# A change to a kernel

A Trainium2 kernel in raw Bass. Each change is traced through the code before it is run; then its result is given, and at the end why.

## The inputs

From the reference program:

~~~python
D_MODEL = 1024
BATCH = 1
SEQ = 256
DEPTH = 1
CHUNK = 64
Q_BLOCK = 128
ATT_HEADS = 8
ATT_HEAD_DIM = 64
ATT_WIDTH = ATT_HEADS * ATT_HEAD_DIM
IDX_HEADS = 8
IDX_DIM = 64
TOPK_MAX = 256
REL_BUCKETS = 32
REL_MAX_DIST = 1024
CONV_CH = 512
CONV_WIDTH = 31
N_BRANCH = 2
PEER_HEADS = 8
N_KEYS = 128
N_EXPERTS = N_KEYS * N_KEYS
PEER_QDIM = 256
PEER_HALF = PEER_QDIM // 2
PEER_TOPK = 16
PEER_TOKEN_BLOCK = 128
PLE_DIM = 256
EPS = 1e-6
IN_WIDTHS = (ATT_WIDTH, ATT_WIDTH, ATT_WIDTH, IDX_HEADS * IDX_DIM, IDX_DIM, IDX_HEADS, 2 * CONV_CH, N_BRANCH * D_MODEL)
IN_TOTAL = 3 * ATT_WIDTH + IDX_HEADS * IDX_DIM + IDX_DIM + IDX_HEADS + 2 * CONV_CH + N_BRANCH * D_MODEL
CTX_LEN = 256
GRID_W = 64
D_MIX = D_MODEL
D_CONV = D_MIX // 2
D_RWKV = D_MIX - D_CONV
RWKV_HEAD = 64
RWKV_HEADS = D_RWKV // RWKV_HEAD
W_LORA = 64
A_LORA = 64
G_LORA = 128
N_DIR = 2
D_FF = ((8 * D_MODEL // 3 + 127) // 128) * 128
PROJ = 3 * D_CONV + 3 * D_RWKV + W_LORA + A_LORA + G_LORA
def setup_inputs(seed=0):
    out = dict(first_inputs(seed))
    for name, value in second_inputs(seed + 1).items():
        if name != "x":
            out[name + "_2"] = value
    return out
def setup_inputs(seed=0):
    import zlib
    import numpy as np
    out = dict(_drawn_inputs(seed))
    spreads = {}
    factors = {'rel_bias': 3.026,
     'b_gate': 5.868,
     'q_norm_g': 3.935,
     'k_norm_g': 4.287,
     'conv_ln_b': 3.869,
     'ple_norm_g': 6.212,
     'ctx_2': 8.0,
     'c_ctx_2': 8.0,
     'ada_b_2': 4.541,
     'rw_w0_2': 3.631,
     'rw_w_up_2': 8.0,
     'rw_a0_2': 2.868,
     'rw_k_k_2': 24.172,
     'rw_k_a_2': 8.0,
     'rw_ln_g_2': 5.931,
     'rw_ln_b_2': 64.0,
     'ffn_conv_b_2': 40.77,
     'norm2_g_2': 3.113}
    for name, (base, spread) in spreads.items():
        noise = np.random.default_rng([zlib.crc32(name.encode()), seed]).standard_normal(out[name].shape)
        drawn = base * np.exp(spread * noise) if base else spread * noise
        out[name] = __import__('jax').numpy.asarray(drawn.astype(out[name].dtype))
    for name, factor in factors.items():
        out[name] = (out[name] * factor).astype(out[name].dtype)
    return out
~~~

## The kernel

This version passes the check below. Parts that the changes do not touch are left out, as marked.

~~~python
from contextlib import ExitStack
import math
import numpy as np
import concourse.bass as bass
from concourse import mybir
F32 = mybir.dt.float32
U32 = mybir.dt.uint32
ALU = mybir.AluOpType
ACT = mybir.ActivationFunctionType
AX_X = mybir.AxisListType.X
P = 128
T = 256
TB = T // P
D = 1024
DC = D // P
AH = 8
# ... lines 17 to 23 left out
PH, NK, PK = 8, 128, 16
NSEL = PH * PK
# ... lines 26 to 29 left out
GW = 64
GR = T // GW
CH = 64
NCH = T // CH
RC = 512 // P
# ... lines 35 to 39 left out
RING = 6
WSLOTS = 2
# ... lines 42 to 142 left out
def build(nc, dram, out_dram):
# ... lines 144 to 147 left out
    with ExitStack() as ctx:
        sems = {}
        def S(name):
            if name not in sems:
                sems[name] = ctx.enter_context(nc.semaphore(name))
            return sems[name]
# ... lines 154 to 157 left out
        class Steps:
            def __init__(self, eng, name):
                self.eng, self.sem, self.n = eng, S(name), 0
            def run(self, ins):
                ins.then_inc(self.sem, 1)
# ... lines 163 to 172 left out
        xres = sb("xres", [P, TB, D])
        actT = sb("actT", [P, DC, T])
        normed = sb("normed", [P, TB, D])
        stat = sb("stat", [P, 64])
        arena = sb("arena", [P, ARENA])
# ... lines 178 to 184 left out
        AUX = whole(ctx.enter_context(nc.psum_tensor("aux", [P, 4, 512], F32)), [P, 4, 512])
# ... lines 186 to 188 left out
            def take(self, n, dt=F32):
                a = arena[:, self.at:self.at + n]
                self.at += n
                assert self.at <= ARENA, self.at
                return a if dt == F32 else a.bitcast(dt)
# ... lines 194 to 205 left out
        toep = r.take(AH * T).rearrange("p (s t) -> p s t", s=AH)
        toepf = r.take(AH * T)
# ... lines 208 to 212 left out
        wi = r.take(TB * AH).rearrange("p (b n) -> p b n", b=TB)
        qk = r.take(4 * AW).rearrange("p (g n) -> p g n", g=4)
        qksq = r.take(4 * AW).rearrange("p (g n) -> p g n", g=4)
        qks = r.take(4 * AH)
# ... lines 217 to 219 left out
        smax = r.take(AH)
        ssum = r.take(AH)
        relu = qksq.rearrange("p g n -> p (g n)")
        prT = qk.rearrange("p g n -> p (g n)").rearrange("p (i t) -> p i t", i=16)
        biasm = r.take(AH * T)
        hbias = biasm[0:AH, 0:3 * P]
        onehot = biasm[0:REL_BUCKETS, 3 * P:6 * P]
        relb = biasm[0:REL_BUCKETS, 6 * P:6 * P + AH]
        assert r.at <= ARENA - 3072
        r = Region()
        eidx = r.take(TB * NSEL, U32).rearrange("p (b n) -> p b n", b=TB)
        gate = r.take(TB * NSEL).rearrange("p (b n) -> p b n", b=TB)
        dots = r.take(8).rearrange("p (g n) -> p g n", g=2)
# ... lines 233 to 239 stand in the diff
        carry = r.take(512)
        onemka = r.take(RC)
        loraup = r.take(2 * 512).rearrange("p (d n) -> p d n", d=2)
        gatebc = r.take(2 * D).rearrange("p (g n) -> p g n", g=2)
# ... lines 244 to 251 left out
        gbc = r.take(D)
# ... lines 253 to 261 left out
        tsc = r.take(NSEL).rearrange("p (g n) -> p g n", g=PH)
        tpos = r.take(NSEL, U32).rearrange("p (g n) -> p g n", g=PH)
        tposf = r.take(NSEL).rearrange("p (g n) -> p g n", g=PH)
        eq = r.take(PK * NCAND).rearrange("p (g n) -> p g n", g=PK)
        eif = r.take(NSEL)
# ... lines 267 to 309 left out
            def take(self, n, dt=F32):
                if self.at < after_rows < self.at + n:
                    self.at = hold
                return Region.take(self, n, dt)
# ... lines 314 to 317 left out
        gup = r.take(512)
# ... lines 319 to 325 left out
        fgbc = r.take(D)
        assert r.at <= after_rows
        r = Region(after_mod)
        pT = r.take(512).rearrange("p (k t) -> p k t", k=2)
# ... lines 330 to 338 left out
        x_back.lora, x_back.pc, x_back.MT, x_back.N = x_m.lora, x_m.pc, x_m.MT, x_m.N
# ... lines 340 to 349 left out
        ctok = Region(after_mod + 1024).take(TB * D).rearrange("p (b n) -> p b n", b=TB)
        cnormed = ctx_m.N.rearrange("p d q c n -> p (d q c n)").rearrange("p (b n) -> p b n", b=TB)
# ... lines 352 to 360 left out
        def sp_weights(sp):
            for i, (name, width, parts) in enumerate(tiles):
# ... lines 363 to 369 left out
                for view, kc, at, n in parts:
                    dst = ring[:, i % WSLOTS, 0:kc * width].rearrange("p (k n) -> p k n", n=width)
                    sp.dma_start(dst[:, :, at:at + n], view).then_inc(S(f"landed{i % WSLOTS}"), 16)
                if i == 0:
                    sp.dma_start(const[:, CONST_HEAD:], dram["const"][:, CONST_HEAD:]).then_inc(S("const_rest"), 16)
# ... lines 375 to 402 left out
        def freed(name):
            return S(f"freed{tile_at[name] % 2}")
        def feat(ps, n=4):
# ... lines 406 to 411 stand in the diff
        def act_norm(act, tag, src, dst, col, ready=(), gain=False):
            blocks = TB if tag == "n6" else 1
            for b in range(blocks):
                for name, v in ready:
                    act.wait_ge(S(name), v if blocks == 1 else b + 1)
                nc.scalar.activation(dst[:, b, :], src[:, b, :], ACT.Square,
                                     accum_out=stat[:, col + b:col + b + 1]).then_inc(S("norm_squares"), 1)
            act.wait_ge(S("norm_squares"), so_far(tag, TB, TB))
            nc.scalar.activation(stat[:, col + 2:col + 4], stat[:, col:col + 2], ACT.Sqrt, scale=1.0 / D,
                                 bias=K("eps")).then_inc(S("norm_root"), 1)
            if not gain:
                act.wait_ge(S("norm_recip"), so_far(tag, 1, 1))
                nc.scalar.activation(dst[:, 0, :], src[:, 0, :], ACT.Copy,
                                     scale=stat[:, col + 4:col + 5]).then_inc(S("normed_ok"), 1)
        def dve_norm(dve, steps, tag, src, dst, col, gain=None, ready=()):
            if tag != "n6":
                for name, v in ready:
                    dve.wait_ge(S(name), v)
                nc.vector.tensor_tensor_reduce(dst[:, 1, :], src[:, 1, :], src[:, 1, :], 1.0, 0.0, ALU.mult, ALU.add,
                                               stat[:, col + 1:col + 2]).then_inc(S("norm_squares"), 1)
            dve.wait_ge(S("norm_root"), so_far(tag, 1, 1))
            nc.vector.reciprocal(stat[:, col + 4:col + 6], stat[:, col + 2:col + 4]).then_inc(S("norm_recip"), 1)
            dve.wait_ge(S("norm_recip"), so_far(tag, 1, 1))
            for b in range(TB) if gain is not None else (1,):
                r_ = stat[:, col + 4 + b:col + 5 + b]
                if gain is None:
                    ins = nc.vector.tensor_scalar(dst[:, b, :], src[:, b, :], r_, None, ALU.mult)
                else:
                    ins = nc.vector.scalar_tensor_tensor(dst[:, b, :], src[:, b, :], r_, gain, ALU.mult, ALU.mult)
                ins.then_inc(S("normed_ok"), 1)
        def pe_turn(pe, tag, src, banks, ready=()):
            pe.wait_ge(S("normed_ok"), so_far(tag, TB, TB))
            for name, v in ready:
# ... lines 445 to 457 left out
        def copy_turned(eng, tag, banks, gain, shift, dst, odd):
            for i in range(odd, DC // 2, 2):
                eng.wait_ge(S("turn_pe"), so_far(tag, DC // 2, i + 1))
                for c in (2 * i, 2 * i + 1):
                    ps = banks[i % len(banks)][:, (c % 2) * T:(c % 2 + 1) * T]
                    g = gain(c) if gain else 1.0
                    if odd:
                        if shift:
                            ins = nc.vector.tensor_scalar(dst[:, c, :], ps, g, shift(c), ALU.mult, ALU.add)
                        else:
                            ins = nc.vector.tensor_scalar(dst[:, c, :], ps, g, None, ALU.mult)
                    else:
                        ins = nc.scalar.activation(dst[:, c, :], ps, ACT.Identity, scale=g,
                                                   bias=shift(c) if shift else 0.0)
                ins.then_inc(S("turn_dve" if odd else "turn_act"), 1)
# ... lines 473 to 476 left out
        HEAD = [2 * (s % 4) + s // 4 for s in range(AH)]
        def part_of(s):
            return slice(64 * (s // 4), 64 * (s // 4) + 64), s % 4
        def pe_project(pe):
            pe.wait_ge(S("const_in"), 16)
            pe.wait_ge(S("rel_in"), 32)
            nc.tensor.matmul(AUX[0:AH, 0, 0:3 * P], relb, onehot, start=True, stop=True).then_inc(S("rel_pe"), 1)
            pe_turn(pe, "n1", normed, aux, ready=[("rel_cp", 1)])
# ... lines 485 to 495 left out
            for b in range(TB):
                for k in range(DC):
                    mm = nc.tensor.matmul(out[:, 512 + b * AH:512 + (b + 1) * AH], actT[:, k, b * P:(b + 1) * P],
# ... lines 499 to 505 stand in the diff
            mm.then_inc(S("toep_pe"), 1)
            pe.wait_ge(S("qk_n"), 1)
            pe.wait_ge(S("toep_cp"), 1)
# ... lines 509 to 534 left out
            for b in range(TB):
# ... lines 536 to 541 left out
                for s_ in range(AH):
# ... lines 543 to 574 left out
        def act_first(act):
# ... lines 576 to 579 left out
            nc.scalar.copy(hbias, AUX[0:AH, 0, 0:3 * P]).then_inc(S("rel_cp"), 1)
# ... lines 581 to 596 left out
            nc.scalar.copy(wi, out[:, 512:512 + TB * AH].rearrange("p (b n) -> p b n", b=TB)).then_inc(freed("kiwi"), 1)
# ... lines 598 to 609 left out
            def gates_of(i):
                ps = feat(product(act, f"gate{i}"))
                for c in range(4):
                    ins = nc.scalar.activation(gates[:, 4 * i + c, :], ps[:, c, :], ACT.Sigmoid,
                                               bias=C("b_gate", 4 * i + c))
                ins.then_inc(freed(f"gate{i}"), 1)
# ... lines 616 to 635 left out
        def dve_first(dve, st):
# ... lines 637 to 646 left out
            for j in range(TAPS):
                for c in range(CC):
                    w = C("conv_w", c * TAPS + j)
                    src = upad[:, c, j:j + T]
# ... lines 651 to 663 left out
            nc.vector.tensor_tensor(qk4, qk4, bc(qks, P, 4 * AH, HD), ALU.mult).then_inc(S("qk_n"), 1)
# ... lines 665 to 667 left out
            for b in range(TB):
# ... lines 669 to 673 left out
                for s_ in range(1, AH):
                    w = wi[:, b, HEAD[s_]:HEAD[s_] + 1]
                    ins = nc.vector.scalar_tensor_tensor(score[:, 0:n], logit[:, s_, 0:n], w, score[:, 0:n],
# ... lines 677 to 679 left out
                ins.then_inc(S("ix_score"), 1)
# ... lines 681 to 684 left out
                for i in range(TOPK // 8):
                    src = score[:, 0:n] if i == 0 else work[:, b, 0:n]
# ... lines 687 to 697 left out
            for b in range(TB):
# ... lines 699 to 709 left out
                nc.vector.tensor_tensor(logit[:, :, 0:n], logit[:, :, 0:n], bc(smax, P, AH, n),
# ... lines 711 to 714 left out
                nc.vector.tensor_tensor(logit[:, :, 0:n], logit[:, :, 0:n], bc(ssum, P, AH, n),
# ... lines 716 to 730 left out
        bias8 = biasm.rearrange("p (s t) -> p s t", s=AH)
        def add_product(dve, name, tag):
            for i in range(2):
                dst = xres[:, :, 512 * i:512 * (i + 1)]
                nc.vector.tensor_tensor(dst, toks(product(dve, f"{name}{i}")), dst, ALU.add).then_inc(
# ... lines 736 to 739 left out
        def sp_start(sp):
            sp.dma_start(xres, dram["x"].rearrange("(b p) d -> p b d", p=P)).then_inc(S("x_in"), 16)
            sp.dma_start(const[:, 0:CONST_HEAD], dram["const"][:, 0:CONST_HEAD]).then_inc(S("const_in"), 16)
            sp.dma_start(small[:, :], dram["small"]).then_inc(S("small_in"), 16)
        def pool_first(pool):
# ... lines 745 to 754 stand in the diff
        GROUP = RING // 2
        TURNS, REST = divmod(NSEL, RING)
        GROUPS = 2 * TURNS + 1
        SUMS = AUX[:, 0:2, :]
        assert 0 < REST <= GROUP
        ON_PE = 2
        assert GROUP == ON_PE + 1 and REST == ON_PE
        def pe_summed(b, t, g):
            return t * (2 * ON_PE) + (GROUPS * b + g) * ON_PE
        def dve_added(b, t, g):
            return t * 2 + ((GROUPS - 1) * b + g)
        def turn_slots(b, t, first=0, count=RING):
            for k in range(first, first + count):
                n = NSEL * b + k
                yield k, n % RING, t * RING + n, t + n // RING + 1
        QUARTERS = 4
# ... lines 771 to 773 left out
        def pe_queries(pe):
            pe_turn(pe, "n2", normed, aux)
            turned(pe, "n2")
            pe.wait_ge(S("keys_in"), 16)
            for i in range(QUARTERS + 1):
                if i < QUARTERS:
# ... lines 780 to 803 left out
        def act_select(act, b, quarter):
# ... lines 805 to 807 left out
            act.wait_ge(S("gate_sub"), QUARTERS * b + quarter + 1)
# ... lines 809 to 826 left out
        def dve_select(dve, st, b, quarter):
# ... lines 828 to 891 left out
            nc.vector.tensor_copy(eidx[:, b, es], eif[:, es]).then_inc(S("eidx_ok"), 1)
# ... lines 893 to 896 left out
            st.link(nc.vector.tensor_reduce(gsum[:, hs], tsc[:, hs], AX_X, ALU.add))
            st.link(nc.vector.reciprocal(gsum[:, hs], gsum[:, hs]))
            nc.vector.tensor_tensor(gate[:, b, es].rearrange("p (h k) -> p h k", h=n_h), tsc[:, hs],
# ... lines 900 to 910 stand in the diff
                    g, j = divmod(k, GROUP)
                    if j == ON_PE:
# ... lines 913 to 927 stand in the diff
            nc.vector.tensor_tensor(acts[:, g, 0:count], gelu[:, g, 0:count],
                                    gate[:, b, bass.ds(t * RING + g * GROUP, count)], ALU.mult).then_inc(S("acts_ok"), 1)
            if count == GROUP:
                dve.wait_ge(S("acts_ok"), t * 2 + (GROUPS * b + g + 1))
# ... lines 932 to 938 stand in the diff
            nc.scalar.activation(gelu[:, g, 0:count], dots[:, g, 0:count], ACT.Gelu_apprx_tanh).then_inc(S("gelu_ok"), 1)
            act.wait_ge(S("acts_ok"), t * 2 + (GROUPS * b + g + 1))
            for k, pos, n, filled in turn_slots(b, t, g * GROUP, count):
                j = k - g * GROUP
                if j < ON_PE:
                    nc.scalar.activation(diag[:, pos, :], K("ident"), ACT.Copy,
                                         scale=acts[:, g, j:j + 1]).then_inc(S("diag_ok"), 1)
        def pe_group(pe, b, t, g, count):
            for k, pos, n, filled in turn_slots(b, t, g * GROUP, count):
                j = k - g * GROUP
# ... lines 949 to 958 stand in the diff
            while first < last:
                t, g = divmod(first, 2)
                if t == TURNS:
                    group(eng, b, t, 0, REST)
                    first += 1
                elif g or t == 0 or last - first < 4:
                    group(eng, b, t, g, GROUP)
                    first += 1
                else:
                    end = min(last // 2, TURNS)
                    with eng.Fori(t, end) as i:
                        group(eng, b, i, 0, GROUP)
                        group(eng, b, i, 1, GROUP)
# ... lines 972 to 979 left out
        def dve_rows_out(dve, b):
            dve.wait_ge(S("row_used"), pe_summed(b + 1, 0, 0))
            dve.wait_ge(S("row_added"), dve_added(b, TURNS, 0))
            nc.vector.tensor_tensor(xres[:, b, :], xres[:, b, :], SUMS.rearrange("p i n -> p (i n)"),
                                    ALU.add).then_inc(S("sums_read"), 1)
        def act_ple(act):
            act_norm(act, "n3", xres, normed, 16, ready=[("sums_read", TB)])
# ... lines 987 to 990 left out
        def dve_ple(dve, st):
            dve_norm(dve, st, "n3", xres, normed, 16, ready=[("sums_read", TB)])
            copy_turned(dve, "n3", aux, lambda c: C("ple_g", c), None, actT, 1)
            for i in range(2):
# ... lines 995 to 997 left out
                nc.vector.tensor_tensor(xres[:, :, cols], xres[:, :, cols], sgate[:, :, cols],
                                        ALU.add).then_inc(S("ple_ok"), 1)
        def pe_ple(pe):
            pe_turn(pe, "n3", normed, aux, ready=[("sums_read", TB)])
            turned(pe, "n3")
            for i in range(2):
# ... lines 1004 to 1010 stand in the diff
                    freed(f"ple_proj{i}"), 1)
            yield
# ... lines 1013 to 1019 stand in the diff
        FEAT_TILES = (0, 1, 2, 3, 6, 7, 8, 9)
        GATE_TILES = (4, 5, 10, 11)
        MOD_STEP = 6
        MOD_PIECES = 1 + len(FEAT_TILES) * DC // MOD_STEP
        GATE_PIECES = 2 + len(GATE_TILES) * DC // MOD_STEP
# ... lines 1025 to 1031 stand in the diff
        def pe_modulation(pe):
            pe.wait_ge(S("silu_c"), 1)
            wait_freed(pe, "peer_q2")
            wait_freed(pe, "peer_q3")
            n = 0
            for at, i in enumerate(FEAT_TILES):
                w, _ = pe_tile(pe, f"ada{i}", buffer=False)
                h, s_ = divmod(at, 4)
# ... lines 1040 to 1070 left out
        def dve_mod_turn(dve, st):
            yield
            dve.wait_ge(S("modt_ok"), 2)
            for half in range(2):
                dst = modT[:, 16 * half:16 * half + 16, :]
                st.run(nc.vector.tensor_tensor(dst, dst, bc(C("ada_b", 24 * half, 16), P, 16, 2), ALU.add))
            st.settle()
            for g, first, n, gain in NORMS.values():
                ins = nc.vector.scalar_tensor_tensor(scaleT[:, g, :], modT[:, first + DC:first + 2 * DC, n], 1.0,
                                                     C(gain, 0, DC), ALU.add, ALU.mult)
            ins.then_inc(S("mod_ok"), 1)
            st.link(nc.vector.tensor_scalar(onemka, C("k_a", 0, RC), -1.0, 1.0, ALU.mult, ALU.add))
            dve.wait_ge(S("mod_ok"), 1)
# ... lines 1084 to 1095 stand in the diff
        def act_gate_in(act):
            for g, at in enumerate((2 * D, 5 * D)):
                act.dma_start(gatebc[:, g, :], dram["ada_b"][at:at + D].partition_broadcast(P)).then_inc(
                    S("gatebc_in"), 16)
# ... lines 1100 to 1114 left out
        def dve_gates(dve, st):
# ... lines 1116 to 1120 left out
            for piece in range(GATE_PIECES - 1):
                for at, i in enumerate(GATE_TILES):
                    if (DC * (at + 1) - 1) // MOD_STEP != piece:
                        continue
                    dst = gatebc[:, at // 2, 512 * (at % 2):512 * (at % 2 + 1)]
                    nc.vector.tensor_tensor(dst, dst, product(dve, f"ada{i}")[:, 0:512], ALU.add).then_inc(
# ... lines 1127 to 1141 left out
        class Solve:
# ... lines 1143 to 1147 left out
            def wait(self, who, g, pair, event):
                ev = self.events[who]
                self.eng.wait_ge(self.sem(who, g), pair * len(ev) + ev.index(event) + 1)
# ... lines 1151 to 1200 left out
        def wait_solves(pe, m, pair):
            for g in range(2):
                for who in ("dve", "act"):
# ... lines 1204 to 1210 stand in the diff
            elif m.apart:
                pe.wait_ge(S(t + "tok_a"), 2)
                pe.wait_ge(S(t + "tok_b"), 1)
            else:
                wait_solves(pe, m, 1)
            for h in range(2):
                for c in range(RC):
                    mm = nc.tensor.matmul(m.wide[h][:, c * T:(c + 1) * T], loraup[64 * h:64 * h + 64, d, c * P:(c + 1) * P],
                                          m.lora[64 * h:64 * h + 64, 0, :], start=True, stop=True)
# ... lines 1220 to 1227 left out
            for i, (src, buf) in enumerate(((m.alpha, 0), (m.b, 1), (m.kd, 0))):
                if i == 2:
                    pe.wait_ge(S(t + "tok_a"), 2 * d + 1)
                for j in range(TB):
                    for c in range(RC):
                        mm = nc.tensor.transpose(m.wide[buf][:, j * 512 + c * P:j * 512 + (c + 1) * P],
                                                 src[:, c, j * P:(j + 1) * P], K("ident"))
# ... lines 1235 to 1238 left out
        def act_direction(act, m, t, d):
# ... lines 1240 to 1243 left out
            for h, (dst, bias) in enumerate(((m.L, "w0"), (m.b, "a0"))):
# ... lines 1245 to 1247 left out
                for c in range(RC):
                    ins = nc.scalar.activation(dst[:, c, :], feat(m.wide[h])[:, c, :], ACT.Sigmoid, bias=C(bias, RC * d + c))
                ins.then_inc(S(t + "sig"), 1)
            act.wait_ge(S(t + "sig"), 2 * d + 2)
            for c in range(RC):
                ins = nc.scalar.activation(m.kd[:, c, :], m.b[:, c, :], ACT.Identity, scale=C("k_a", c),
                                           bias=onemka[:, c:c + 1])
            ins.then_inc(S(t + "kd"), 1)
# ... lines 1256 to 1261 left out
            for dst, src, factor in exps:
                nc.scalar.activation(dst, src, ACT.Exp, scale=factor).then_inc(S(t + "exp"), 1)
# ... lines 1264 to 1266 left out
            for i, dst in ((1, m.atok), (3, m.ktok)):
                act.wait_ge(S(t + "tok_pe"), 3 * d + i)
                nc.scalar.copy(dst, toks(m.wide[0])).then_inc(S(t + "tok_a"), 1)
                yield
        def dve_direction(dve, st, m, t, d):
# ... lines 1272 to 1284 left out
            ins = nc.vector.tensor_tensor(by_chunk(m.y), bc(m.pc, P, RC * NCH, CH), by_chunk(m.cum), ALU.subtract)
            if d:
                st.link(ins)
                yield STEP
                ins = nc.vector.tensor_tensor(m.cum, m.y, m.L, ALU.add)
            ins.then_inc(S(t + "logs"), 1)
# ... lines 1291 to 1404 left out
        def act_pair(act, m, t, d, j):
            full, pair = m.full, 2 * d + j
            sv_ = Solve(act, full)
            for g in range(2):
# ... lines 1409 to 1414 left out
                src = m.atok[:, j, :].rearrange("p (q n) -> p q n", n=P)[:, :, 64 * g:64 * g + 64]
                nc.scalar.copy(X[:, :, 0:HD], src).then_inc(sv_.sem("act", g), 1)
# ... lines 1417 to 1440 left out
        def dve_pair(dve, st, m, t, d, j):
# ... lines 1442 to 1445 left out
            for g in range(2):
                bk = banks_of(full, g)
                AT, A, Bm = m.group[g][:3]
                for event, dst, bank, mask in (("B", Bm, 2, over_t), ("AT", AT, 0, over_t), ("A", A, 1, over_s)):
                    sv_.wait("pe", g, pair, event)
                    nc.vector.tensor_tensor(dst, four_of(bk[bank]), mask, ALU.mult).then_inc(sv_.sem("dve", g), 1)
# ... lines 1452 to 1469 left out
            for g in range(2):
                part, bk = slice(64 * g, 64 * g + 64), banks_of(full, g)
                for c in range(2):
                    sv_.wait("pe", g, pair, f"M{c}")
                    dst = m.MT[part, d, :, 2 * j + c, :]
                    nc.vector.tensor_tensor(dst, dst, bk[c][part, 0:256].rearrange("p (q n) -> p q n", q=RC),
                                            ALU.add).then_inc(sv_.sem("dve", g), 1)
                if full:
# ... lines 1478 to 1481 left out
                    dst, src = m.yT[part, :, tj], four_of(bk[3])[part]
                    if d == 0:
                        ins = nc.vector.tensor_copy(dst, src)
                    else:
                        ins = nc.vector.tensor_tensor(dst, dst, src, ALU.add)
                    ins.then_inc(sv_.sem("dve", g), 1)
# ... lines 1488 to 1490 left out
        def pe_chain(pe, m, t):
# ... lines 1492 to 1495 left out
            for step in range(NCH):
                pe.wait_ge(S(t + "hist"), 1 + 4 * step)
# ... lines 1498 to 1506 left out
        def dve_chain(dve, st, m, t):
            if m.full:
                ins = nc.vector.tensor_copy(m.hist[:, 0].rearrange("p d q n -> p (d q n)"), carry)
            else:
                ins = nc.vector.memset(m.hist[:, 0], 0.0)
            ins.then_inc(S(t + "hist"), 1)
# ... lines 1513 to 1515 left out
            for step in range(NCH):
                for g in range(2):
                    part = slice(64 * g, 64 * g + 64)
                    dve.wait_ge(S(t + "chain"), 2 * step + g + 1)
# ... lines 1520 to 1560 left out
        def act_lora(act, m, t, name):
# ... lines 1562 to 1565 left out
            nc.scalar.copy(m.lora[64:P, 0, :], ps[64:P, 0:T]).then_inc(freed(name), 1)
# ... lines 1567 to 1575 left out
        def pe_x_in(pe):
            pe_turn(pe, "n4", normed, aux, ready=[("ple_ok", 2)])
# ... lines 1578 to 1593 left out
        def act_x_in(act):
            act_norm(act, "n4", xres, normed, 32, ready=[("ple_ok", 2)])
            gain, shift = modulated("x1")
            copy_turned(act, "n4", aux, gain, shift, actT, 0)
            def take(name, dst):
                nc.scalar.copy(dst, feat(product(act, name))).then_inc(freed(name), 1)
# ... lines 1600 to 1605 left out
            next(direction)
            take("x_r", x_m.r)
            next(direction)
            take("x_cc", ucc[:, :, 1:T + 1])
# ... lines 1610 to 1616 stand in the diff
            copy_turned(dve, "n4", aux, gain, shift, actT, 1)
            st.run(nc.vector.memset(ucc[:, :, 0:1], 0.0))
            st.run(nc.vector.memset(ucc[:, :, T + 1:T + 2], 0.0))
            all_of(dve_scan_common(dve, st, x_m, "x"))
# ... lines 1621 to 1632 left out
            for tap in (0, 1, 2):
                for c in range(RC):
                    w, src = C("short_w", 3 * c + tap), ucc[:, c, tap:tap + T]
                    st.settle(RC - 1)
                    if tap == 0:
                        st.run(nc.vector.tensor_scalar(acc[:, c, :], src, w, None, ALU.mult))
                    else:
                        st.run(nc.vector.scalar_tensor_tensor(acc[:, c, :], src, w, acc[:, c, :],
# ... lines 1641 to 1673 left out
        def head_means(dst, src, name):
            flat = src.rearrange("p c t -> p (c t)")
            for i in range(2):
                mm = nc.tensor.matmul(dst[i], K("head_mean"), flat[:, 512 * i:512 * (i + 1)], start=True, stop=True)
            mm.then_inc(S(name), 1)
        GV = G[1 - tile_at["rw_out0"] % 2]
        def pe_chain_x(pe):
            steps = pe_chain(pe, x_m, "x")
            next(steps)
# ... lines 1683 to 1689 stand in the diff
            mm.then_inc(S("rgate_pe"), 1)
            all_of(steps)
        def dve_chain_x(dve, st):
# ... lines 1693 to 1734 left out
        def add_gated(dve, st, name, gate_, temps):
            for i in range(2):
# ... lines 1737 to 1742 left out
                nc.vector.tensor_tensor(xres[:, :, cols], xres[:, :, cols], tmp, ALU.add).then_inc(S(name + "_ok"), 1)
        def pe_ff(pe):
            pe_turn(pe, "n5", normed, aux, ready=[("rw_out_ok", 2)])
# ... lines 1746 to 1761 left out
                        mm.then_inc(S("tile_done"), 1)
        def act_ff(act):
            act_norm(act, "n5", xres, normed, 40, ready=[("rw_out_ok", 2)])
# ... lines 1765 to 1771 stand in the diff
                if i >= 2:
                    act.wait_ge(S("taps"), 2 * (i - 1))
                for c in range(2):
# ... lines 1775 to 1780 left out
        def dve_ff(dve, st):
            st.link(nc.vector.memset(img, 0.0))
            dve.sem_inc(S("img_zero"), 1)
            dve_norm(dve, st, "n5", xres, normed, 40, ready=[("rw_out_ok", 2)])
            gain, shift = modulated("x2")
            copy_turned(dve, "n5", aux, gain, shift, actT, 1)
            for i in range(FC // 2):
                at = 2 * (i % 2)
                dve.wait_ge(S("img_ok"), 2 * i + 2)
                for tap in range(9):
                    dy, dx = divmod(tap, 3)
                    for c in range(2):
                        f = 2 * i + c
                        src = img[:, at + c, dy:dy + GR, dx:dx + GW]
                        dst = facc[:, at + c, :].rearrange("p (y x) -> p y x", y=GR)
                        w = C("ffn_w", 9 * f + tap)
                        st.settle(1)
                        if tap == 0:
                            st.run(nc.vector.tensor_scalar(dst, src, w, None, ALU.mult))
                        elif tap < 8:
                            st.run(nc.vector.scalar_tensor_tensor(dst, src, w, dst, ALU.mult, ALU.add))
                        else:
                            nc.vector.scalar_tensor_tensor(dst, src, w, dst, ALU.mult, ALU.add).then_inc(S("taps"), 1)
# ... lines 1804 to 1806 left out
                ins = nc.vector.tensor_tensor(ffT[:, 2 * i:2 * i + 2, :], fsil[:, at:at + 2, :],
                                              ps[:, 512:1024].rearrange("p (c t) -> p c t", c=2), ALU.mult)
                ins.then_inc(freed(f"up{i}"), 1)
                wait_freed(dve, f"up{i}")
                dve.sem_inc(S("ff_ok"), 2)
        def dve_end(dve, st):
            last = f"down{(FC + 3) // 4 - 1}"
            for b in range(TB):
                dve.wait_ge(S("tile_done"), tile_at[last] + 1 + b)
# ... lines 1816 to 1822 stand in the diff
        def sp_end(sp):
            for b in range(TB):
                sp.wait_ge(S("normed_ok"), so_far("n6", TB, b + 1))
                sp.dma_start(out_dram[b * P:(b + 1) * P, :], normed[:, b, :]).then_inc(S("out"), 16)
# ... lines 1827 to 1850 left out
        beside = [select_stage(b, q) for b in range(TB) for q in range(QUARTERS) if b or q]
# ... lines 1852 to 1943 left out
def kernel(**inputs):
    from concourse import bacc
    from concourse.bass_utils import run_bass_kernel_spmd
    a = {k: np.ascontiguousarray(v) for k, v in inputs.items()}
    def cols(v):
        return np.ascontiguousarray(v).reshape(-1, P).T
    C_, n_small = small_columns()
    small = np.zeros((P, n_small), np.float32)
# ... lines 1952 to 1958 left out
    put("q_g", np.tile(a["q_norm_g"][0], 2)[:, None])
    put("k_g", np.tile(a["k_norm_g"][0], 2)[:, None])
# ... lines 1961 to 1973 left out
    put("c", np.concatenate([cols(a["c_2"][0]), cols(a["c_ctx_2"])], axis=1))
    heads = [2 * (s % 4) + s // 4 for s in range(AH)]
    arrays = {
        "x": a["x"][0],
        "small": small,
        "const": consts_array(),
        "onehot": bucket_onehot(),
# ... lines 1981 to 1987 stand in the diff
        "g_up": a["rw_g_up_2"][0],
        "ada_b": a["ada_b_2"][0],
        "final_g": a["final_g_2"],
# ... lines 1991 to 1996 left out
    dram = {k: nc.dram_tensor("in_" + k, v.shape, F32, kind="ExternalInput").ap() for k, v in arrays.items()}
    out = nc.dram_tensor("out", (T, D), F32, kind="ExternalOutput").ap()
    build(nc, dram, out)
    r = run_bass_kernel_spmd(nc, [{"in_" + k: v for k, v in arrays.items()}], core_ids=[0])
    return r.results[0]["out"].reshape(1, T, D)
~~~

## The check

Each version is built for the chip and then run in the instruction-level simulator with its race detector on. The run must end, and the outputs must be finite and agree with the reference within bounds. A version can fail by a data race, a semaphore race, a deadlock, NaN or inf, wrong values, a read of memory that it has not written, or a refusal by the build. The simulator fills memory that was never written with NaN and refuses most reads of bytes that still belong to an earlier tile.

## Change 1, to the kernel above

~~~diff
--- before.py
+++ after.py
@@ -233,7 +233,8 @@
         gelu = r.take(8).rearrange("p (g n) -> p g n", g=2)
         acts = r.take(8).rearrange("p (g n) -> p g n", g=2)
         diag = r.take(8 * P).rearrange("p (g n) -> p g n", g=8)
-        rows = r.take(RING * 2 * D).rearrange("p (g n) -> p g n", g=RING)
+        urows = r.take(RING * D).rearrange("p (g n) -> p g n", g=RING)
+        vrows = r.take(RING * D).rearrange("p (g n) -> p g n", g=RING)
         after_rows = r.at
         modT = r.take(4 * DC * 2).rearrange("p (g n) -> p g n", n=2)
         scaleT = r.take(3 * DC).rearrange("p (g n) -> p g n", g=3)
@@ -406,6 +407,13 @@
             return ps[:, 0:n * T].rearrange("p (c t) -> p c t", c=n)
         def toks(ps):
             return ps[:, :].rearrange("p (b n) -> p b n", b=TB)
+        ACT_LOADS = ("lora", "ctx", "pT", "gup", "fg")
+        def act_load(act, name, dst, src):
+            if ACT_LOADS.index(name):
+                act.wait_ge(S("act_load"), 16 * ACT_LOADS.index(name))
+            act.dma_start(dst, src).then_inc(S("act_load"), 16)
+        def act_loaded(name):
+            return 16 * (ACT_LOADS.index(name) + 1)
         NORM_ORDER = ("n1", "n2", "nc", "n3", "n4", "n5", "n6")
         def so_far(tag, per_norm, n):
             return NORM_ORDER.index(tag) * per_norm + n
@@ -499,7 +507,7 @@
                                           w[:, k, P:P + AH], start=(k == 0), stop=(k == DC - 1))
             mm.then_inc(S("tile_done"), 1)
         def pe_attention(pe):
-            pe.wait_ge(S("toep_in"), 16)
+            pe.wait_ge(S("rel_in"), 64)
             turned(pe, "n1")
             for i in range(4):
                 mm = nc.tensor.matmul(aux[i], K("flip"), toepf[:, 512 * i:512 * (i + 1)], start=True, stop=True)
@@ -745,10 +753,10 @@
             pool.dma_start(relb, dram["rel_bias"]).then_inc(S("rel_in"), 16)
             pool.dma_start(onehot, dram["onehot"]).then_inc(S("rel_in"), 16)
             pool.wait_ge(S("rel_cp"), 1)
-            pool.dma_start(scratch, hbias).then_inc(S("scr"), 16)
-            pool.wait_ge(S("scr"), 16)
+            pool.dma_start(scratch, hbias).then_inc(S("rel_in"), 16)
+            pool.wait_ge(S("rel_in"), 48)
             overlap = bass.AP(scratch.tensor, 0, [[1, P], [3 * P, AH], [1, T]])
-            pool.dma_start(toepf.rearrange("p (s t) -> p s t", s=AH), overlap).then_inc(S("toep_in"), 16)
+            pool.dma_start(toepf.rearrange("p (s t) -> p s t", s=AH), overlap).then_inc(S("rel_in"), 16)
             pool.dma_start(keysT, dram["keysT"]).then_inc(S("keys_in"), 16)
             pool.dma_start(gbc, dram["ffn_norm_g"].partition_broadcast(P)).then_inc(S("gbc_in"), 16)
         scratch = nc.dram_tensor("bias_rows", (AH, 3 * P), F32, kind="Internal").ap()
@@ -900,11 +908,26 @@
                                     bc(gsum[:, hs], P, n_h, PK), ALU.mult).then_inc(S("gates_done"), 1)
             dve.wait_ge(S("gates_done"), turn + 1)
             yield
+        U_AHEAD = RING // 2
         def pool_rows(pool):
-            for n in range(TB * NSEL):
+            def gather(n, ring_, table, name):
                 b, i = divmod(n, NSEL)
-                if i % (NSEL // QUARTERS) == 0:
-                    pool.wait_ge(S("eidx_ok"), QUARTERS * b + i // (NSEL // QUARTERS) + 1)
+                nc.gpsimd.indirect_dma_start(
+                    out=ring_[:, n % RING, :], out_offset=None, in_=dram[table],
+                    in_offset=bass.IndirectOffsetOnAxis(ap=eidx[:, b, i:i + 1], axis=0),
+                ).then_inc(S(f"{name}{n % RING}"), 16)
+            for step in range(TB * NSEL + U_AHEAD):
+                if step < TB * NSEL:
+                    b, i = divmod(step, NSEL)
+                    if i % (NSEL // QUARTERS) == 0:
+                        pool.wait_ge(S("eidx_ok"), QUARTERS * b + i // (NSEL // QUARTERS) + 1)
+                    if step >= RING:
+                        former = divmod(step - RING, NSEL)
+                        pool.wait_ge(S("dots_ok"), GROUPS * former[0] + former[1] // GROUP + 1)
+                    gather(step, urows, "peer_u", "urow")
+                n = step - U_AHEAD
+                if n < 0:
+                    continue
                 if n >= RING:
                     former = divmod(n - RING, NSEL)
                     t, k = divmod(former[1], RING)
@@ -913,15 +936,12 @@
                         pool.wait_ge(S("row_added"), dve_added(former[0], t, g) + 1)
                     else:
                         pool.wait_ge(S("row_used"), pe_summed(former[0], t, g) + j + 1)
-                nc.gpsimd.indirect_dma_start(
-                    out=rows[:, n % RING, :], out_offset=None, in_=dram["experts"],
-                    in_offset=bass.IndirectOffsetOnAxis(ap=eidx[:, b, i:i + 1], axis=0),
-                ).then_inc(S(f"row{n % RING}"), 16)
+                gather(n, vrows, "peer_v", "vrow")
         def dve_group(dve, b, t, g, count):
             for k, pos, n, filled in turn_slots(b, t, g * GROUP, count):
-                dve.wait_ge(S(f"row{pos}"), filled * 16)
+                dve.wait_ge(S(f"urow{pos}"), filled * 16)
                 j = k - g * GROUP
-                ins = nc.vector.tensor_tensor_reduce(rows[:, pos, 0:D], normed[:, b, :], rows[:, pos, 0:D], 1.0, 0.0,
+                ins = nc.vector.tensor_tensor_reduce(urows[:, pos, :], normed[:, b, :], urows[:, pos, :], 1.0, 0.0,
                                                      ALU.mult, ALU.add, dots[:, g, j:j + 1])
             ins.then_inc(S("dots_ok"), 1)
             dve.wait_ge(S("gelu_ok"), t * 2 + (GROUPS * b + g + 1))
@@ -932,7 +952,8 @@
                 added = dve_added(b, t, g)
                 if not isinstance(added, int) or added > 0:
                     dve.wait_ge(S("row_added"), added)
-                nc.vector.scalar_tensor_tensor(xres[:, b, :], rows[:, pos, D:2 * D], acts[:, g, ON_PE:GROUP],
+                dve.wait_ge(S(f"vrow{pos}"), filled * 16)
+                nc.vector.scalar_tensor_tensor(xres[:, b, :], vrows[:, pos, :], acts[:, g, ON_PE:GROUP],
                                                xres[:, b, :], ALU.mult, ALU.add).then_inc(S("row_added"), 1)
         def act_group(act, b, t, g, count):
             act.wait_ge(S("dots_ok"), t * 2 + (GROUPS * b + g + 1))
@@ -949,10 +970,11 @@
                 if j == ON_PE:
                     continue
                 pe.wait_ge(S("diag_ok"), pe_summed(b, t, g) + j + 1)
+                pe.wait_ge(S(f"vrow{pos}"), filled * 16)
                 first = isinstance(t, int) and t == 0 and k == 0
                 last = isinstance(t, int) and t == TURNS and k == REST - 1
                 for i in range(2):
-                    mm = nc.tensor.matmul(SUMS[:, i, :], diag[:, pos, :], rows[:, pos, D + 512 * i:D + 512 * (i + 1)],
+                    mm = nc.tensor.matmul(SUMS[:, i, :], diag[:, pos, :], vrows[:, pos, 512 * i:512 * (i + 1)],
                                           start=first, stop=last, skip_group_check=True)
                 mm.then_inc(S("row_used"), 1)
         def groups_of_rows(eng, group, b, first, last):
@@ -1004,7 +1026,7 @@
                 pe_tokens(pe, f"ple_gate{i}", actT)
         def act_ple_proj(act):
             act.wait_ge(S("cdone"), 1)
-            act.dma_start(pT, dram["pT"].rearrange("(k p) t -> p k t", p=P)).then_inc(S("pT_in"), 16)
+            act_load(act, "pT", pT, dram["pT"].rearrange("(k p) t -> p k t", p=P))
             yield
             for i in range(2):
                 nc.scalar.copy(pproj[:, :, 512 * i:512 * (i + 1)], toks(product(act, f"ple_proj{i}"))).then_inc(
@@ -1013,7 +1035,7 @@
         def pe_ple_proj(pe):
             yield
             pe.wait_ge(S("cdone"), 1)
-            pe.wait_ge(S("pT_in"), 16)
+            pe.wait_ge(S("act_load"), act_loaded("pT"))
             for i in range(2):
                 pe_tokens(pe, f"ple_proj{i}", pT)
             yield
@@ -1025,7 +1047,7 @@
         NORMS = dict(x1=(0, 0, 0, "norm1_g"), ctx=(1, 0, 1, "norm1_g"), x2=(2, 2 * DC, 0, "norm2_g"))
         def act_modulation(act):
             wait_freed(act, "mix_out1")
-            act.dma_start(loraup, dram["lora_up"].rearrange("d p n -> p d n")).then_inc(S("lora_in"), 16)
+            act_load(act, "lora", loraup, dram["lora_up"].rearrange("d p n -> p d n"))
             act.wait_ge(S("cpad_zero"), 1)
             nc.scalar.activation(cpad[:, :, 0:2], C("c", 0, 2 * DC).rearrange("p (n k) -> p k n", n=2),
                                  ACT.Silu).then_inc(S("silu_c"), 1)
@@ -1084,12 +1106,12 @@
             yield
         def act_ctx_load(act):
             act.wait_ge(S("sc_pe"), QUARTERS * TB)
-            act.dma_start(ctok, dram["ctx"].rearrange("(b p) d -> p b d", p=P)).then_inc(S("ctx_in"), 16)
+            act_load(act, "ctx", ctok, dram["ctx"].rearrange("(b p) d -> p b d", p=P))
         def act_ctx_norm(act):
             act.wait_ge(S("gates_done"), QUARTERS * TB)
-            act_norm(act, "nc", ctok, cnormed, 24, ready=[("ctx_in", 16)])
+            act_norm(act, "nc", ctok, cnormed, 24, ready=[("act_load", act_loaded("ctx"))])
         def dve_ctx_norm(dve, st):
-            dve_norm(dve, st, "nc", ctok, cnormed, 24, ready=[("ctx_in", 16)])
+            dve_norm(dve, st, "nc", ctok, cnormed, 24, ready=[("act_load", act_loaded("ctx"))])
         def modulated(norm):
             g, first, n, _ = NORMS[norm]
             return (lambda c: scaleT[:, g, c:c + 1]), (lambda c: modT[:, first + c, n:n + 1])
@@ -1204,7 +1226,7 @@
                     sv_ = Solve(pe, m.full)
                     sv_.wait(who, g, pair, sv_.events[who][-1])
         def pe_direction(pe, m, t, d):
-            pe.wait_ge(S("lora_in"), 16)
+            pe.wait_ge(S("act_load"), act_loaded("lora"))
             if d == 0:
                 pe.wait_ge(S(t + "vt_cp"), 1)
                 pe.wait_ge(S(t + "kk_max"), 1)
@@ -1610,7 +1632,7 @@
             all_of(direction)
             next(back["act"])
             take("x_cb", cb)
-            act.dma_start(gup, dram["g_up"]).then_inc(S("gup_in"), 16)
+            act_load(act, "gup", gup, dram["g_up"])
         def dve_x_in(dve, st):
             dve_norm(dve, st, "n4", xres, normed, 32, ready=[("ple_ok", 2)])
             gain, shift = modulated("x1")
@@ -1683,7 +1705,7 @@
             pe.wait_ge(S("rk_ok"), 1)
             head_means([aux[0], aux[1]], x_m.x, "bonus_pe")
             next(steps)
-            pe.wait_ge(S("gup_in"), 16)
+            pe.wait_ge(S("act_load"), act_loaded("gup"))
             for c in range(RC):
                 mm = nc.tensor.matmul(AUX[:, 2 + c // 2, (c % 2) * T:(c % 2 + 1) * T], gup[:, c * P:(c + 1) * P],
                                       x_m.lora[:, 1, :], start=True, stop=True)
@@ -1765,7 +1787,7 @@
             gain, shift = modulated("x2")
             copy_turned(act, "n5", aux, gain, shift, actT, 0)
             act.wait_ge(S("img_zero"), 1)
-            act.dma_start(fgbc, dram["final_g"].partition_broadcast(P)).then_inc(S("fg_in"), 16)
+            act_load(act, "fg", fgbc, dram["final_g"].partition_broadcast(P))
             for i in range(FC // 2):
                 ps = product(act, f"up{i}")
                 at = 2 * (i % 2)
@@ -1816,7 +1838,7 @@
                 st.link(nc.vector.tensor_tensor(normed[:, b, :], AUX[:, 2 * b:2 * b + 2, :].rearrange("p i n -> p (i n)"),
                                                gatebc[:, 1, :], ALU.mult))
                 nc.vector.tensor_tensor(xres[:, b, :], xres[:, b, :], normed[:, b, :], ALU.add).then_inc(S("x5_ok"), 1)
-            dve.wait_ge(S("fg_in"), 16)
+            dve.wait_ge(S("act_load"), act_loaded("fg"))
             dve_norm(dve, st, "n6", xres, normed, 48, gain=fgbc)
         def act_end(act):
             act_norm(act, "n6", xres, normed, 48, ready=[("x5_ok", TB)], gain=True)
@@ -1981,7 +2003,7 @@
         "rel_bias": np.ascontiguousarray(a["rel_bias"][:, heads]),
         "keysT": np.ascontiguousarray(a["peer_sub_keys"][0].reshape(2 * PH, NK, P).transpose(2, 0, 1)),
         "ffn_norm_g": a["ffn_norm_g"][0],
-        "experts": np.concatenate([a["peer_u"][0], a["peer_v"][0]], axis=1),
+        "peer_u": a["peer_u"][0], "peer_v": a["peer_v"][0],
         "pT": np.ascontiguousarray(a["p"][0, 0].T),
         "ctx": a["ctx_2"][0],
         "lora_up": np.concatenate([a["rw_w_up_2"][0], a["rw_a_up_2"][0]], axis=1),
~~~

### Trace

1. Hunks in order.
   - Arena: `rows` [P, 6, 2048] becomes `urows` and `vrows`, each [P, 6, 1024].
   - `act_load` / `act_loaded`: one semaphore `act_load` for five ScalarE-issued loads.
   - `pe_attention`: waits `rel_in` 64 instead of `toep_in` 16.
   - `pool_first`: `scr` and `toep_in` fold into `rel_in`.
   - `pool_rows`: two gathers per step, u ahead of v by `U_AHEAD` = 3, with semaphores `urow0..5` and `vrow0..5`.
   - `dve_group`: dots from `urows`, scaled add from `vrows` after a `vrow` wait.
   - `pe_group`: a `vrow` wait, matmuls from `vrows`.
   - `act_ple_proj`, `pe_ple_proj`, `act_modulation`, `act_ctx_load`, the ctx norms, `pe_direction`, `act_x_in`, `pe_chain_x`, `act_ff`, `dve_end`: renamed waits and loads.
   - Host: `peer_u` and `peer_v` as separate DRAM inputs.

2. Arena space. Before: 6·2·1024 = 12288 words; after: 6·1024 twice = 12288. `after_rows` does not move, so every later region keeps its address. Each table row is now 1024 fp32, which matches the [P, 1024] slot.

3. `rel_in`. The first two DMAs bring it to 32, and PE waits 32. The third DMA is issued after `pool.wait_ge(S("rel_cp"), 1)`, and `rel_cp` follows the PE matmul that followed the wait for 32. So the 32 can only come from the two full loads. The third gives 48; the Pool queue waits for 48 before it issues the fourth, so 48 is unambiguous too; 64 means `toepf` landed. The old `scr` wait is preserved in the 48.

4. `act_load`. Could a partial count from two loads in flight meet a wait? Load number i first waits 16·i, so at most one is in flight; DMA k's engines cannot fill another's count. `lora` = 16, `ctx` = 32, `pT` = 48, `gup` = 64, `fg` = 80. Does the ScalarE issue order match the tuple? `pT` follows `cdone`, `gup` ends `act_x_in`, `fg` is in `act_ff`. The place of `act_modulation` before `act_ctx_load` lies in the schedule lines left out; nothing printed contradicts it. Semaphore names: five become one, `scr` and `toep_in` go, six row names become twelve. Net: −4 −2 +6 = 0.

5. Constants: NSEL = 128, RING = 6, so TURNS = 21, REST = 2, GROUP = 3, GROUPS = 43. Slot of row n is n % 6, and `filled` is n // 6 + 1 in global numbering: b = 1, k = 0, t = 0 gives n = 128, slot 2, filled 22. Gathers use the same global n, so slots and counts agree.

6. `urows` reuse. Step 6 waits `dots_ok` 43·0 + 0//3 + 1 = 1, group 0's dots. Step 11 waits 5//3 + 1 = 2. Step 134 has former (1, 0) and waits 44, the first group of b = 1. Step 133 has former (0, 127): 127//3 + 1 = 43, the REST group. The increment sits on the last reduce of the group, and VectorE is strict FIFO, so earlier reads and the in-place product are covered. This closes.

7. `vrows` reuse. v(6) waits `row_used` 1, v(8) waits `row_added` 1 (former k = 2). Both consumers now wait `vrow{pos}` ≥ filled·16 before reading, and each row has just one consumer, PE for j < 2 or VectorE for j = 2. The next gather on a slot follows that consumer, so `vrow` waits cannot be met by another fill. The last v, n = 255, is issued at step 258, the last of the range.

8. Deadlock in the lag? Step 8 gathers u(8) after `dots_ok` 1; v(5) was also issued at step 8. DVE group 1 needs u(5) and v(5). Step 8 needs only `dots_ok` for group 0, given by u(0..2). Step 9 needs `dots_ok` 2, given by u(3..5), and v(6) needs `row_used` 1, given by v(0). The queue advances.

9. What did the removed combined wait carry besides rows? Before, dots for row n needed `row{pos}` filled, and that gather was issued only after `row_used` of n − 6, where that was one of PE's rows. `act_group` writes `diag[:, pos, :]` after `dots_ok` and `acts_ok`, with no wait on `row_used` of its own. So the old chain PE reads diag(n−6) → `row_used` → gather → `row` → dots → `acts_ok` → ScalarE writes diag(n) ordered the overwrite. Now dots depend on `urow` only. Does some other path still order it?

10. By hand for the first reuse, group 2 (t = 1, g = 0), n = 6, pos = 0. ScalarE writes `diag[:, 0, :]` after `acts_ok` 3. VectorE reached that after u(6), u(7), u(8), issued at Pool steps 6 to 8. Pool waits on the v side before u(8) stop at step 7, n = 4, which is below RING, so none names `row_used`. VectorE at the end of group 1 waited `vrow5`, a gather issued at step 8 with n = 5, again with no `row_used` wait. `gelu_ok` and `row_added` come from ScalarE and VectorE. No edge comes from PE. PE's read of `diag[:, 0, :]` for n = 0 waits for `diag_ok` 1 and `vrow0` 16, and signals `row_used` 1, which is first waited at step 9, for v(6).

11. Middle trip, group G inside b = 0, rows 3G and 3G+1. u(3G+2) is issued at step 3G+2, after step 3G+1 handled v(3G−2), whose wait names row 3G−8. The DVE wait on `vrow` for 3G−1 adds v(3G−1), whose wait is `row_added` for 3G−7. The needed PE reads are 3G−6 and 3G−5. The newest known is 3G−8, two PE rows short. So the gap repeats on every turn.

12. Could `diag` having 8 slots save it? It is taken with g = 8, but the index is `pos` = n % 6, so only six are used and row n lands exactly on row n−6's matrix. Nor does `diag_ok` help: it runs from ScalarE to PE. `act_group` is printed in full, and the only waits are `dots_ok` and `acts_ok`. The engines are unordered without semaphores, as the Trainium skill's architecture page puts it, so the write and the matmul's stationary read are unordered.

13. Neighbours with the same shape. `acts[:, g]` is overwritten by group G after `gelu_ok` of G, which ScalarE issues after its diag copies of G−2, in FIFO order; closed. `dots[:, g]`: VectorE waited `gelu_ok` of G−2; closed. `eidx` for the lagging v gathers is not rewritten within b.

14. Weighing. The row rings, merged semaphores and host tables hold up. The one fault is the ScalarE overwrite of `diag[:, pos, :]` against PE's read for the row six earlier, first met at row 6 of block 0. The missing edge is there on every schedule, even where timing would give right values, so the race detector should report it first. Forecast: a data race on `diag`.

Verdict before the run: it fails with a data race (chance of passing: 6 in 100).

### Result

The version failed with a data race.

~~~text
RaceCondition: Single-core race (core 0)
WRITE(arena) without proper synchronization with prior op READ(arena) which is PE instruction #695, but this WRITE is only synchronized with PE instructions through #693.
Prior Instruction I-989 :  PE Matmult out=[dt.float32@aux_set+512:[[2048, 128], [1, 512]]] in=[dt.float32@arena_set+8216:[[35584, 128], [1, 512]], dt.float32@arena_set+536:[[35584, 128], [1, 128]]] start_tensor_calc=True stop_tensor_calc=False tile_size=(128, 128) tile_position=(0, 0)  update:S[row_used]++1
Current Instruction I-5324 : ACT Activation wait:S[acts_ok]>=3 out=[dt.float32@arena_set+536:[[35584, 128], [1, 128]]] in=[dt.float32@const_set:[[2676, 128], [1, 128]], 0, dt.float32@arena_set+528:[[35584, 128], [1, 1]], 0] func=ActivationFunctionType.Copy  update:S[diag_ok]++1
~~~

## Trying a fix

Steps 9 to 12 found this. The ACT write at `arena_set+536`, waiting `acts_ok` 3, is row 6's `diag[:, 0, :]`. PE matmul I-989 reads that matrix for row 0 and raises `row_used`, on which `act_group` never waits.

~~~diff
--- before.py
+++ after.py
@@ -960,4 +960,8 @@
             nc.scalar.activation(gelu[:, g, 0:count], dots[:, g, 0:count], ACT.Gelu_apprx_tanh).then_inc(S("gelu_ok"), 1)
             act.wait_ge(S("acts_ok"), t * 2 + (GROUPS * b + g + 1))
+            if g == 0:
+                used = pe_summed(b, t, 0)
+                if not isinstance(used, int) or used > 0:
+                    act.wait_ge(S("row_used"), used)
             for k, pos, n, filled in turn_slots(b, t, g * GROUP, count):
                 j = k - g * GROUP
~~~

At each turn's start ScalarE waits until PE has used every row of earlier turns: 4 for t = 1, 86 for block 1. That covers both groups' `diag` slots, block seam included. The new risk is a deadlock. PE's previous group needs diagonals already queued and v rows whose gathers depend only on older groups, so the cycle stays open; the left-out order of selection beside rows is the remaining doubt. No space or semaphore is added. Chance of passing: 88 in 100.

The patched version passed the check.

The pass confirms that the missing `row_used` wait was the fault, and that the left-out stage order, the forecast's doubt, does not deadlock in the check; the patched version was not run on a chip. The patch cures the race but adds more order than needed: group 2 needs rows 0 and 1 read, yet waits for 4. ScalarE's diagonal writes at a turn's start lose their overlap with PE's previous group. "every row" should be PE's rows. Nor do the v gathers depend only on older groups: near a quarter's edge they stand in the Pool queue behind a u gather that waits for `eidx_ok`, which the selection raises. A `row_used` wait in `dve_group` before it raises `acts_ok` could also serve.

## Why change 1 failed

Before the change, the single gather of row n waited for `row_used` of row n-6, where that was one of PE's rows, and row n's dots waited for the gather, so `acts_ok` carried PE's progress to ScalarE. The v gather now carries that wait `U_AHEAD` steps behind the u gather. The rule, that engines are ordered only through semaphores, is on the Trainium skill's architecture page. On a chip, a late PE could multiply by row 6's weights (not run).

The trace in hindsight. Steps 9 and 10 decided it: the removed chain, then the slot and the `acts_ok` count that the message reports. The constants, slots, `filled` values, `dots_ok` waits 1, 2, 44 and 43, and the rows 3G-8, 3G-6 and 3G-5 recount correctly.

Step 11 says too much in "the gap repeats on every turn": turn 0 of block 0 overwrites no earlier diagonal, so groups 0 and 1 are free of it. Turn 0 of block 1 may be free too: `dve_rows_out` for block 0 waits for `row_used` 86, and if VectorE runs it before block 1's rows, `acts_ok` carries that order to ScalarE. Its place in the schedule is in lines left out.

Step 4 left the place of `act_modulation` before `act_ctx_load` to lines left out. The patched version keeps the load order, the `rel_in` merge and the lag of step 8, and its pass shows no fault there in the check, though no run tested any of them alone.

To carry over. When one gather and its semaphore are split into two, list every buffer, not only the ring, whose reuse was ordered through the old wait. Here `diag` was freed by the `row_used` wait ahead of the combined gather.
